# A change to a kernel

A Trainium2 kernel in raw Bass. Each change is traced through the code before it is run; then its result is given, and at the end why.

## The inputs

From the reference program:

~~~python
D_MODEL = 1024
BATCH = 1
SEQ = 256
DEPTH = 2
N_A_LAYERS = DEPTH // 2
N_B_LAYERS = DEPTH - N_A_LAYERS
HEAD_DIM = 64
RWKV_HEADS = D_MODEL // HEAD_DIM
DECAY_LORA = 64
AAA_LORA = 64
GATE_LORA = 160
ATTN_HEADS = D_MODEL // HEAD_DIM
KV_HEADS = 4
GROUP = ATTN_HEADS // KV_HEADS
WINDOW = 128
BLOCK = 128
D_FF = 2816
CONV_WIDTH = 3
RMS_EPS = 1e-6
GN_EPS = 64e-5
NEG_INF = -1e30
N_MIXERS = 2
CHUNK = 128
GMLP_WIDTH = 2 * D_MODEL
GMLP_GROUPS = 8
GMLP_GROUP_DIM = GMLP_WIDTH // GMLP_GROUPS
FOX_HEAD_DIM = 64
FOX_HEADS = D_MODEL // FOX_HEAD_DIM
FOX_WIDTH = FOX_HEADS * FOX_HEAD_DIM
Q_BLOCK = 128
D_FF_2 = 4 * D_MODEL
N_GMLP = (DEPTH + 1) // 2
N_FOX = DEPTH // 2
LN_EPS = 1e-5
_drawn_inputs = setup_inputs
def setup_inputs(seed=0):
    out = dict(first_inputs(seed))
    for name, value in second_inputs(seed + 1).items():
        if name != "x":
            out[name + "_2"] = value
    return out
def setup_inputs(seed=0):
    import zlib
    import numpy as np
    out = dict(_drawn_inputs(seed))
    spreads = {}
    factors = {'w_decay1': 8.0,
     'w_decay2': 8.0,
     'sinks': 5.565,
     'conv_b': 3.408,
     'gmlp_ln_g_2': 8.0,
     'gmlp_ln_b_2': 8.0,
     'fox_q_g_2': 30.947,
     'fox_k_g_2': 33.54,
     'mix_norm_g_2': 5.824,
     'mlp_norm_g_2': 3.805}
    for name, (base, spread) in spreads.items():
        noise = np.random.default_rng([zlib.crc32(name.encode()), seed]).standard_normal(out[name].shape)
        drawn = base * np.exp(spread * noise) if base else spread * noise
        out[name] = __import__('jax').numpy.asarray(drawn.astype(out[name].dtype))
    for name, factor in factors.items():
        out[name] = (out[name] * factor).astype(out[name].dtype)
    return out
~~~

## The kernel

This version passes the check below. Parts that the changes do not touch are left out, as marked.

~~~python
from contextlib import ExitStack
import concourse.bass as bass
from concourse import mybir
ACT = mybir.ActivationFunctionType
ALU = mybir.AluOpType
F32 = mybir.dt.float32
F32R = mybir.dt.float32r
AXX = mybir.AxisListType.X
P = 128
T = 256
NT = T // P
D = 1024
# ... lines 13 to 21 left out
RAW, RING = 6, 3
# ... lines 23 to 36 left out
def weight_stream(A):
    slots, at = [], {}
# ... lines 39 to 43 left out
        at[name] = len(slots)
# ... lines 45 to 61 left out
    phase("kept", [("KEPT",), ("KEPT",)])
# ... lines 63 to 98 left out
def build(nc, A, out):
    slots, at = weight_stream(A)
    special = [n for n, s in enumerate(slots) if s[0] in ("L1A", "L1G", "L2", "G2", "KEPT")]
    def unit0(n):
        return 2 * (n - sum(s < n for s in special))
# ... lines 104 to 106 left out
    with ExitStack() as ctx:
        def sb(name, shape, dt=F32):
            return ctx.enter_context(nc.sbuf_tensor(name, shape, dt))
        def sem(name):
            return ctx.enter_context(nc.semaphore(name))
        x_sb = sb("x_sb", [P, NT, D])
        xs = sb("xs", [P, NT, D])
        raw = sb("raw", [P, RAW, 2048])
        uhi = sb("uhi", [P, RING, 1024], F32R)
        ulo = sb("ulo", [P, RING, 1024], F32R)
# ... lines 117 to 166 left out
        gate_kept = raw[:, at["kept"] % RAW, :].rearrange("p (n c) -> p n c", c=D)
        bonus_kept = raw[:, (at["kept"] + 1) % RAW, :].rearrange("p (n c) -> p n c", c=D)
# ... lines 169 to 175 left out
        def core_at(g):
            return raw[:, :, :].rearrange("p r c -> p (r c)"), 2048 * ((at["v"] + 2 * g) % RAW)
# ... lines 178 to 188 left out
        def core_kept(n, g, name):
# ... lines 190 to 192 left out
            r = S(S_W + 512 * (g + 1), 512) if name == "TT" else                 raw[:, (at["v"] + 2 * g + 1) % RAW, 1536:2048]
            return r.rearrange("p (j u t) -> p j u t", u=2, t=HD)
        def core_u(n):
            return S(S_X + 1024 * n, 1024).rearrange("p (c j i) -> p c j i", c=2, i=HD)
        def core_tok(n, k):
            return S(S_X + 2048 + 2048 * n + 1024 * k, 1024)
        CORE_MM = {"a2": (("AdT", "Ad"),), "a4": (("A2T", "A2"), ("A2T", "Y0")), "a8": (("A4", "A4T"), ("A4T", "Y1")),
                   "x": (("A8T", "Y2"),), "l": (("AoT", "Xn"),), "lz": (("LT", "Z"),),
                   "lw": (("LT", "Z1"),), "z2": (("LT", "Z2"),)}
        TURNED = (0, 0, 4, 0, 4, 4, 0, 0)
        O_SPLITS = [("a2", 0, 1), ("a4", 0, 0), ("a8", 0, 0), ("a8", 0, 1)]
        CORE_NEED = {"a4": ["a2"], "a8": ["a4"], "x": ["a8"], "l": ["x", "sb"], "lz": ["l"], "lw": ["lz"], "z2": ["lw"],
                     "rv": ["sk"], "yk": ["sk"]}
        CORE_TI = {"a4": "a2", "a8": "a4", "lz": "x"}
        CORE_BANKS = {"rs": 1, "u": 1, "sv": 1, "bonus": 1, "kn": 1, "y": 0, "ys": 0, "yk": 0, "a2": 1, "x": 1, "l": 1, "lz": 1, "lw": 1, "z2": 1}
        ti_stages = [st for st in stages if st[0] in ("a2", "a4", "x")]
        ring_bank, ring_use, ring_total, held = {}, {}, [0] * 8, []
        ring_last = [-8, -7, -6, -5, -12, -11, -10, -9]
        for k, st in enumerate(stages):
            if st[0] == "st":
                n = stage_no[("sv", st[1], st[2])]
                ring_bank[k], ring_use[k] = ring_bank[n], ring_use[n]
                held.remove(ring_bank[k][0])
                continue
            free = range(8)
            if k < stage_no[("bonus", 0, 0)] or k > stage_no[("yk", 1, 0)]:
                free = range(4, 8)
            elif k > stage_no[("yk", 0, 0)]:
                free = range(2, 8)
            free = [b for b in free if b not in held and (b >= 4 or st[0] != "sv")]
            ring_bank[k] = sorted(free, key=lambda b: ring_last[b])[0:CORE_BANKS.get(st[0], 2)]
            if st[0] == "sv":
                held.append(ring_bank[k][0])
            ring_use[k] = []
            for b in ring_bank[k]:
                ring_last[b] = k
                ring_total[b] += 1
                ring_use[k].append(ring_total[b])
        head_cols = xs[:, 0, 0:T].rearrange("p (f c) -> p f c", c=32)
        head_rows = xs[:, 1, :].rearrange("p (f c) -> p f c", c=P)
        k_squares = gb[:, 0:2, :].rearrange("p g (f t) -> p (g f) t", t=T)
        def swa_kz(g, u):
            return S(W_KZ).rearrange("p (g u t) -> p g u t", u=2, t=T)[:, g, u, :]
        def fox_z(off):
            return S(off, 4096).rearrange("p (f u t) -> p f u t", u=2, t=T)
        def att_P(h):
            return S(AT_S + 384 * (h % 3), 384)
        def att_PT(h):
            return S(AT_PT + 384 * (h % 2), 384)
        def hid(buf, k):
            return buf[:, 2 * k:2 * k + 2, :]
        def ffn_buf(q):
            return 2 if q == NP1 - 1 else q % 2
# ... lines 246 to 251 stand in the diff
        consts_in = sem("consts_in")
        gb_in = [sem(f"gb_in{i}") for i in range(3)]
        built = sem("built")
        heads_built = sem("heads_built")
        pool_step = sem("pool_step")
        vec_ps = sem("vec_ps")
        vec_done = sem("vec_done")
        x_ready = sem("x_ready")
        x_tok = sem("x_tok")
        half_ps = sem("half_ps")
        x_part = sem("x_part")
        xsq_done = sem("xsq_done")
        xroot_done = sem("xroot_done")
        xscale_done = sem("xscale_done")
        spread_ps = sem("spread_ps")
        spread_done = sem("spread_done")
        scaled_done = sem("scaled_done")
        sq_done = sem("sq_done")
        rms_done = sem("rms_done")
        xs_done = sem("xs_done")
        tr_done = sem("tr_done")
        hT_done = sem("hT_done")
        xhi_done = sem("xhi_done")
        xlo_done = sem("xlo_done")
        hsq_done = sem("hsq_done")
        heps_done = sem("heps_done")
        hrms_done = sem("hrms_done")
        lora2_ps = sem("lora2_ps")
        lora2a_ps = sem("lora2a_ps")
        gpart_done = sem("gpart_done")
        proj_done = sem("proj_done")
        xx_done = sem("xx_done")
        lw_done = sem("lw_done")
        bon_done = sem("bon_done")
        mix_done = sem("mix_done")
        mixhi_done = sem("mixhi_done")
        mixlo_done = sem("mixlo_done")
        lora_ps = sem("lora_ps")
        lora_done = sem("lora_done")
        v_done = sem("v_done")
        rhi_done = sem("rhi_done")
        rlo_done = sem("rlo_done")
        rmix_done = sem("rmix_done")
        ksum_done = sem("ksum_done")
        knorm_done = sem("knorm_done")
        krecip_done = sem("krecip_done")
        omka_done = sem("omka_done")
        dd_done = sem("dd_done")
        ee_done = sem("ee_done")
        ops_done = sem("ops_done")
        core_ps = sem("core_ps")
        moved = [sem(f"moved{b}") for b in range(8)]
# ... lines 304 to 369 left out
        def slot_of(m):
            return unit_slot[m]
# ... lines 372 to 377 left out
        def landed_at(n):
            return 16 * sum(n_dmas(k) for k in range(n % RAW, n + 1, RAW))
        def kind(n):
            return "D" if slots[n][0] in ("D", "DK") else "U"
        def raw_unit(n, j):
            r = raw[:, n % RAW, :]
            if n in O_EARLY:
                r = S((S_X, S_MB)[O_EARLY.index(n)])
            if kind(n) == "D":
                return r[:, 1024 * j:1024 * j + 1024]
            return r.rearrange("p (k c) -> p k c", c=256)[:, :, 128 * j:128 * j + 128]
        O_AHEAD = [unit0(at["o"]) + RING, unit0(at["o"]) + RING + 1]
        EXTRA_FROM = {"ffn0": unit0(at["ffn0"]) + 1, "gd": unit0(at["gd"]) + 3, "fo": unit0(at["fo"]) + 5}
        EXTRA_TO = {"ffn0": unit0(at["gv"]) + 4, "gd": unit0(at["fk"]) + 4, "fo": len(unit_slot)}
        LAST_EXTRA = (unit0(at["ao"]), unit0(at["ffn1"]))
        GD_THIRD = unit0(at["gd"]) + 11
        def home(m):
            if m in O_AHEAD:
                return ("ahead", O_AHEAD.index(m))
            r = m % 6
            zone = [k for k in EXTRA_FROM if EXTRA_FROM[k] <= m < EXTRA_TO[k]]
            if r < 3 or not zone:
                return ("ring", m % RING)
            if r == 5 and (LAST_EXTRA[0] <= m < LAST_EXTRA[1] or zone[0] == "gd" and m < GD_THIRD):
                return ("ring", m % RING)
            return ("extra", r - 3)
        HOME = [home(m) for m in range(len(unit_slot))]
        BEFORE = [max([k for k in range(m) if HOME[k] == HOME[m]], default=None) for m in range(len(unit_slot))]
        def ring_of(m):
            kind_, e = HOME[m]
            if kind_ == "ring":
                return uhi[:, e, :], ulo[:, e, :]
            if kind_ == "extra":
                return more[:, e, 0, :], more[:, e, 1, :]
            return [b[:, 4 * e:4 * e + 4, :].rearrange("p f t -> p (f t)") for b in (xm_hi, xm_lo)]
        def extra_free(act, m):
            if m == EXTRA_FROM["ffn0"]:
                act.wait_ge(y_done, 4)
                act.wait_ge(lo_done, unit0(at["o"]) + 4)
            if m == LAST_EXTRA[1] + 1:
                act.wait_ge(att_on, 4)
            if m == EXTRA_FROM["gd"]:
                act.wait_ge(vln_done, 2)
            if m == GD_THIRD:
                act.wait_ge(prod_done, 2 * NP1 + 4)
            if m == EXTRA_FROM["fo"]:
                act.wait_ge(att_on, 8)
        def ring_unit(buf, m, n):
            r = ring_of(m)[0 if buf is uhi else 1]
            return r if kind(n) == "D" else r.rearrange("p (k c) -> p k c", c=128)
        def split_hi(act, m, i=None):
            if m >= len(unit_slot):
                return
            n, j = slot_of(m)
            k, u = (0, 0) if i is None else (16 * i, 12 * i)
            if n in O_EARLY:
                act.wait_ge(o_in[O_EARLY.index(n)], 16)
            else:
                act.wait_ge(landed[n % RAW], k + landed_at(n))
            if i is None:
                extra_free(act, m)
                if BEFORE[m] is not None:
                    act.wait_ge(unit_done, BEFORE[m] + 1)
# ... lines 441 to 448 stand in the diff
            dve.wait_ge(hi_done, u + m + 1)
            nc.vector.tensor_tensor(ring_unit(ulo, m, n), raw_unit(n, j),
                                    ring_unit(uhi, m, n).bitcast(F32), ALU.subtract).then_inc(lo_done, 1)
        FFN_TAIL = ((8, ((56, 57), (57, 58), (58, 60))), (9, ((60, 61), (61, 62), (62, 64))),
                    (10, ((64, 65), (65, 66), (66, 70))))
        MLP_TAIL = ((12, (54, 58)), (13, (58, 60)), (14, (60, 62)), (15, (62, 68)))
        def split_all(split, eng, m0, units):
            for k in range(*units):
                split(eng, m0 + k)
            return m0 + units[1]
        def mm(o, l, r, start, stop):
            return nc.tensor.matmul(o, l, r, start=start, stop=stop, skip_group_check=True)
# ... lines 461 to 466 stand in the diff
                mm(o, wh, mlo[:, k, :], False, False)
                last = mm(o, wl, mhi[:, k, :], False, k == NF - 1)
            return last.then_inc(unit_done, 1)
        def u_unit_wide(pe, m, o):
            pe.wait_ge(lo_done, m + 1)
            for k in range(NF):
                wh, wl = (b[:, 128 * k:128 * k + 128] for b in ring_of(m))
                mm(o, wh, xn[:, k, :, :].rearrange("p h t -> p (h t)"), k == 0, k == NF - 1)
                last = mm(o[:, 0:T], wl, xn_hi[:, k, :], False, k == NF - 1)
            return last.then_inc(unit_done, 1)
        def u_units_first(pe, m, outs, mhi, mlo, n0, hi_split, lo_split, halfway=None, low_outs=None):
            low_outs = low_outs or outs
            w = [[b.rearrange("p (k c) -> p k c", c=128) for b in ring_of(m + j)] for j in range(2)]
            for k in range(NF):
                if k == NF // 2 and halfway is not None:
                    halfway()
                pe.wait_ge(hi_split, n0 + k + 1)
                if k == 0:
                    pe.wait_ge(lo_done, m + 1)
                mm(outs[0], w[0][0][:, k, :], mhi[:, k, :], k == 0, False)
                mm(outs[0], w[0][1][:, k, :], mhi[:, k, :], False, False)
                if k == 0:
                    pe.wait_ge(hi_done, m + 2)
                mm(outs[1], w[1][0][:, k, :], mhi[:, k, :], low_outs is not outs and k == 0, False)
                if halfway is not None:
                    if k == 0:
                        pe.wait_ge(lo_done, m + 2)
                    mm(outs[1], w[1][1][:, k, :], mhi[:, k, :], False, False)
            if halfway is None:
                pe.wait_ge(lo_done, m + 2)
                for k in range(NF):
                    mm(outs[1], w[1][1][:, k, :], mhi[:, k, :], False, False)
            for j in range(2):
                for k in range(NF):
                    if j == 0:
                        pe.wait_ge(lo_split, n0 + k + 1)
                    last = mm(low_outs[j], w[j][0][:, k, :], mlo[:, k, :], False, k == NF - 1)
                last.then_inc(unit_done, 1)
# ... lines 505 to 510 stand in the diff
            for tok in range(NT):
                t = slice(P * tok, P * tok + P)
                for half in range(2):
                    c = slice(512 * half, 512 * half + 512)
                    if tok == 1 and half == 1 and n is not None:
                        pe.wait_ge(x_ready, n)
                    mm(acc(tok, half, base), lhi[:, t], wh[:, c], first, False)
                    mm(acc(tok, half, base), lhi[:, t], wl[:, c], False, False)
                if n0 is None:
                    for half in range(2):
                        c = slice(512 * half, 512 * half + 512)
                        last = mm(acc(tok, half, base), llo[:, t], wh[:, c], False, final)
            if n0 is not None:
                pe.wait_ge(xlo_done, n0)
                for tok in range(NT):
                    t = slice(P * tok, P * tok + P)
                    for half in range(2):
                        c = slice(512 * half, 512 * half + 512)
                        last = mm(acc(tok, half, base), llo[:, t], wh[:, c], False, final)
            return last.then_inc(unit_done, 1)
        XS_PIECES = [(0, 0), (0, 2), (1, 0), (1, 1), (1, 2)]
        def d_last_pair(pe, m, lhi, llo, base=0, beside=None):
            def products(tok, j, half, final):
                t, c = slice(P * tok, P * tok + P), slice(512 * half, 512 * half + 512)
                wh, wl = (b[:, c] for b in ring_of(m + j))
                mm(acc(tok, half, base), lhi[:, j, t], wh, False, False)
                mm(acc(tok, half, base), lhi[:, j, t], wl, False, False)
                return mm(acc(tok, half, base), llo[:, j, t], wh, False, final)
            for half in range(2):
                for j in range(2):
                    if half == 0:
                        pe.wait_ge(lo_done, m + j + 1)
                    last = products(0, j, half, j == 1)
                last.then_inc(half_ps, 1)
            for half in range(2):
                last = products(1, 0, half, False)
            last.then_inc(unit_done, 1)
            for half in range(2):
                if half and beside is not None:
                    beside()
                products(1, 1, half, True).then_inc((half_ps, unit_done)[half], 1)
        def d_gemm(pe, name, lhi, llo, nk=NF, base=0, before=None, by_token=False, n0=None, beside=None, n=None):
            m0 = unit0(at[name])
            for k in range(nk - 2 if by_token else nk):
                if before is not None:
                    before(k)
                d_unit(pe, m0 + k, lhi[:, k, :], llo[:, k, :], k == 0, k == nk - 1, base=base,
                       n0=None if n0 is None else n0 + k + 1, n=n if k == 0 else None)
            if by_token:
                if before is not None:
                    before(nk - 2)
                d_last_pair(pe, m0 + nk - 2, lhi[:, nk - 2:nk, :], llo[:, nk - 2:nk, :], base, beside)
        block = ctx.enter_context(nc.Block())
        @block.sync
        def _(sp):
            for n in range(NT):
                sp.dma_start(x_sb[:, n, :], A["x"][0][P * n:P * n + P, :]).then_inc(x_in[n], 16)
            def load(n, i=None):
                s = slots[n]
                if s[0] == "KEPT":
                    return
                if n >= RAW:
                    o = n - RAW
                    if o in special:
                        sp.wait_ge(*[(lora_ps, 2), (lora2_ps, 4), (lora_ps, 4), (gate_ps, 2), (y_done, 4),
                                      (y_done, 4)][special.index(o)])
                        if slots[o][0] == "L2":
# ... lines 578 to 583 stand in the diff
                        sp.dma_start(S((S_X, S_MB)[e]).rearrange("p (t c) -> p t c", c=1024),
                                     s[1][s[2]:s[2] + 256, s[3]:s[3] + 1024].rearrange("(t p) c -> p t c", p=P))\
                            .then_inc(o_in[e], 16)
                        return
                    if n in O_PIECES:
                        for g in range(2):
                            k = stage_no[("z2", 1, g)]
                            for b, use in zip(ring_bank[k], ring_use[k]):
                                sp.wait_ge(moved[b], use)
                        for q in range(4):
                            late = stage_no[("z2", 1, 1)] + 2 * (4 * O_PIECES.index(n) + q) + 2
                            sp.wait_ge(core_ps, min(late, len(stages)))
                            c = slice(256 * q, 256 * q + 256)
                            sp.dma_start(raw[:, n % RAW, :].rearrange("p (t c) -> p t c", c=1024)[:, :, c],
                                         s[1][s[2]:s[2] + 256, c].rearrange("(t p) c -> p t c", p=P))\
                                .then_inc(landed[n % RAW], 16)
                        return
                dst = raw[:, n % RAW, :]
                done = landed[n % RAW]
                step = 0
                if i is not None:
                    step = i * ((slots[n + RAW][2] - s[2]))
                if s[0] == "U":
                    sp.dma_start(dst.rearrange("p (k c) -> p k c", c=256),
                                 s[1].rearrange("(k p) c -> p k c", p=P)[:, :, bass.ds(s[2] + step, 256)])\
                        .then_inc(done, 16)
                elif s[0] == "D":
                    src = s[1][bass.ds(s[2] + step, 256), s[3]:s[3] + 1024]
                    sp.dma_start(dst.rearrange("p (t c) -> p t c", c=1024), src.rearrange("(t p) c -> p t c", p=P))\
                        .then_inc(done, 16)
                elif s[0] == "DK":
                    sp.dma_start(dst.rearrange("p (t c) -> p t c", c=512),
                                 s[1][s[2]:s[2] + 512, :].rearrange("(t p) c -> p t c", p=P)).then_inc(done, 16)
                elif s[0] == "L1A":
                    v = dst[:, 0:1024].rearrange("p (k c) -> p k c", c=128)
                    for j, w in enumerate((A["w_decay1"], A["a1"])):
                        sp.dma_start(v[:, :, 64 * j:64 * j + 64], w[0].rearrange("(k p) c -> p k c", p=P))\
                            .then_inc(done, 16)
                elif s[0] == "L1G":
                    sp.dma_start(dst[:, 0:1280].rearrange("p (k c) -> p k c", c=160),
                                 A["g1"][0].rearrange("(k p) c -> p k c", p=P)).then_inc(done, 16)
                elif s[0] == "L2":
                    sp.dma_start(dst[0:64, 0:1024], A["w_decay2"][0]).then_inc(done, 16)
                    sp.dma_start(dst[64:128, 0:1024], A["a2"][0]).then_inc(done, 16)
                elif s[0] == "G2":
                    sp.dma_start(dst[:, 0:1024], A["g2"][0][0:128, :]).then_inc(done, 16)
                    for i in range(4):
                        c = 512 * (i % 2)
                        sp.dma_start(dst[32 * i:32 * i + 32, 1024:1536], A["g2"][0][128:160, c:c + 512])\
                            .then_inc(done, 16)
            def ffn_stream(n0, head, body_slots, iters, total):
                for n in range(n0, n0 + head):
                    load(n)
                with sp.Fori(0, iters) as i:
# ... lines 638 to 643 left out
            ffn_stream(at["ffn0"], 2, RAW, 4, 3 * NP1)
            for n in range(at["kvd"], at["ffn1"]):
                load(n)
            ffn_stream(at["ffn1"], 2, RAW, 4, 3 * NP1)
            for n in range(at["gv"], at["mlp0"]):
                load(n)
            ffn_stream(at["mlp0"], 1, RAW, 4, 2 * NP2)
            for n in range(at["fk"], at["mlp1"]):
                load(n)
            ffn_stream(at["mlp1"], 1, RAW, 4, 2 * NP2)
            for n, s, v, c in ((0, x_tok, 8, slice(0, D)), (1, x_part, 16, slice(0, 512)), (1, x_ready, 8, slice(512, D))):
                sp.wait_ge(s, v)
                sp.dma_start(out[0][P * n:P * n + P, c], x_sb[:, n, c]).then_inc(out_done, 16)
            sp.wait_ge(out_done, 48)
# ... lines 658 to 660 left out
        def _(pool):
# ... lines 662 to 678 left out
                for i in range(4):
                    keep(head_rows[32 * i:32 * i + 32, 2 * i:2 * i + 2, :].rearrange("p e (u c) -> p e u c", c=HD),
                         [[-2, 2], [-1, 2], [0, HD]], 0, 1, ALU.is_equal)
            nc.gpsimd.memset(ident[:, :], 0.0)
            nc.gpsimd.memset(epsc[:, 0:1], RMS_EPS)
            nc.gpsimd.memset(epsc[:, 1:2], GN_EPS)
            nc.gpsimd.memset(epsc[:, 2:3], LN_EPS)
            nc.gpsimd.memset(epsc[:, 3:4], 0.0)
            step(nc.gpsimd.memset(hT[:, :, 0:1], 0.0))
            keep(ident[:, :], [[-1, P]], 0, 1, ALU.not_equal, 1.0)
            pool.sem_inc(built, 1)
            cw = A["conv_w"].rearrange("l j (f p) -> (l j f) p", p=P)
            rows = [(stg[0:8, 1, :], A["w_decay0"].rearrange("l (f p) -> (l f) p", p=P)),
                    (stg[8:16, 1, :], A["a0"].rearrange("l (f p) -> (l f) p", p=P)),
                    (stg[16:24, 1, :], A["k_k"].rearrange("l (f p) -> (l f) p", p=P)),
                    (stg[24:32, 1, :], A["k_a"].rearrange("l (f p) -> (l f) p", p=P)),
                    (stg[32:40, 1, :], A["r_k"].rearrange("l (f h) i -> (l f) (h i)", h=2)),
                    (stg[40:56, 1, :], A["mix_norm_g_2"].rearrange("l (f p) -> (l f) p", p=P)),
                    (stg[56:72, 1, :], A["mlp_norm_g_2"].rearrange("l (f p) -> (l f) p", p=P)),
                    (stg[72:80, 1, :], A["kv_g"].rearrange("(f p) -> f p", p=P)),
                    (stg[80:81, 1, 0:64], A["fox_q_g_2"]), (stg[80:81, 1, 64:128], A["fox_q_g_2"]),
                    (stg[81:82, 1, 0:64], A["fox_k_g_2"]), (stg[81:82, 1, 64:128], A["fox_k_g_2"]),
                    (stg[:, 2, :], cw[0:128, :]), (stg[:, 3, :], cw[128:256, :]), (stg[0:8, 4, :], cw[256:264, :]),
                    (stg[8:96, 4, :], A["conv_b"].rearrange("l (f p) -> (l f) p", p=P))]
            assert len(rows) == NCONST
            for d_, s_ in rows:
                pool.dma_start(d_, s_).then_inc(consts_in, 16)
            nc.gpsimd.memset(ones[:, :], 1.0)
            nc.gpsimd.memset(bones[:, :], 0.0)
            blocks = gb[:, 0, 0:512].rearrange("p (k t) -> p k t", t=P)
            nc.gpsimd.memset(blocks, 1.0)
            step(nc.gpsimd.memset(gb[:, 1, 0:T], 1.0))
            nc.gpsimd.memset(gb[:, 1, 0:T].rearrange("p (c t) -> p c t", t=HD)[:, :, 0:1], 0.0)
            step(nc.gpsimd.memset(causal[:, :], 1.0))
            nc.gpsimd.memset(bones[0:64, 0:64], 1.0)
            step(nc.gpsimd.memset(bones[64:128, 64:128], 1.0))
            keep(causal[:, :], [[1, P]], 0, -1)
            for k in (0, 1):
                keep(blocks[:, k, :], [[1, P]], -1, -1)
            keep(blocks[:, 1, :].rearrange("p (b r) -> p b r", r=16), [[-16, 8], [0, 16]], 0, 1)
            keep(blocks[:, 2, :].rearrange("p (b r) -> p b r", r=16), [[16, 8], [0, 16]], -1, -1)
            for h in range(2):
                r = slice(64 * h, 64 * h + 64)
                nc.gpsimd.tensor_copy(tm[r, 0, :], causal[r, r])
                nc.gpsimd.tensor_copy(tm[r, 1:4, :], blocks[r, 0:3, r])
                last = nc.gpsimd.tensor_copy(tm[r, 4, :], ident[r, r])
            step(last)
            pool.sem_inc(built, 1)
            pool.wait_ge(tr_done, 4)
            head_selectors()
            pool.sem_inc(heads_built, 1)
            def row(dst, src, s):
                n = src.shape[-1]
# ... lines 732 to 737 stand in the diff
            row(gb[:, 0, :], g[0, 1:2, :], gb_in[0])
            pool.wait_ge(x_ready, 1)
            row(gb[:, 1, :], g[0, 3:4, :], gb_in[1])
            row(gb[:, 0, :], g[1, 1:2, :], gb_in[0])
            row(gb[:, 2, :], g[1, 3:4, :], gb_in[2])
            pool.wait_ge(tr_done, 4 * 3)
            kz = S(W_KZ).rearrange("p (g u t) -> p g u t", u=2, t=T)
            step(nc.gpsimd.memset(kz[0:64, :, 1, :], 0.0))
            step(nc.gpsimd.memset(kz[64:128, :, 0, :], 0.0))
            pool.sem_inc(kz_built, 1)
            step(nc.gpsimd.memset(S(AT_MASK, 384), 0.0))
            for o in (0, 256):
                keep(S(AT_MASK + o, P), [[-1, P]], 0, 1, fill=-1e30)
            keep(S(AT_MASK + 128, P), [[1, P]], -1, -1, fill=-1e30)
            pool.dma_start(S(AT_SINK, H), A["sinks"][0:1, :].to_broadcast([P, H])).then_inc(aux_in, 16)
            pool.sem_inc(mask_done, 1)
            pool.wait_ge(x_ready, 3)
            pool.dma_start(S(G_W, 1024).rearrange("p (g s) -> p g s", s=P),
                           A["gmlp_w_s_2"][0].rearrange("g t s -> t g s")).then_inc(aux_in, 16)
            pool.dma_start(S(G_BS, 1024), A["gmlp_b_s_2"].rearrange("a g t -> a (g t)").to_broadcast([P, 1024]))\
                .then_inc(aux_in, 16)
            pool.wait_ge(unit_done, unit0(at["gv"]) + 1)
            pool.dma_start(S(G_LG, 2048), A["gmlp_ln_g_2"][0:1, :].to_broadcast([P, 2048])).then_inc(aux_in, 16)
            pool.dma_start(S(G_LB, 2048), A["gmlp_ln_b_2"][0:1, :].to_broadcast([P, 2048])).then_inc(aux_in, 16)
            pool.wait_ge(tr_done, 4 * 7)
            pool.dma_start(S(F_WF, 128).rearrange("p (k h) -> p k h", h=H),
                           A["fox_w_in_2"][0].rearrange("(k p) c -> p k c", p=P)[:, :, 4096:4112])\
                .then_inc(aux_in, 16)
            bf = A["fox_b_f_2"].rearrange("a (j u) -> u j a", u=2)
            for u in range(2):
                pool.dma_start(S(F_BF, 1)[8 * u:8 * u + 8, :], bf[u], allow_slow_non_contiguous=True)\
                    .then_inc(aux_in, 16)
            pool.wait_ge(aux_in, 16 * 8)
            nc.gpsimd.tensor_copy(S(F_WP, 128).rearrange("p (k u j) -> p k u j", u=2, j=8),
                                  S(F_WF, 128).rearrange("p (k j u) -> p k u j", u=2, j=8)).then_inc(wf_done, 1)
            pool.wait_ge(wf_done, 1)
            qz, kz = fox_z(F_QZ), fox_z(F_KZ)
            for z, fill in ((kz, 0.0), (qz, 1.0)):
                if fill:
                    pool.wait_ge(tr_done, 4 * 8)
                step(nc.gpsimd.memset(z[0:64, :, 1, :], fill))
                step(nc.gpsimd.memset(z[64:128, :, 0, :], fill))
            pool.sem_inc(kz_built, 1)
            step(nc.gpsimd.memset(S(AT_MASK, 384), 0.0))
            for o in (0, 256):
                keep(S(AT_MASK + o, P), [[-1, P]], 0, 1, fill=-3e38)
            pool.sem_inc(mask_done, 1)
            pool.wait_ge(cum_done, 1)
            for u in range(2):
                pool.dma_start(kz[64 * (1 - u):64 * (1 - u) + 1, :, u, :],
                               S(F_CUM, T)[8 * u:8 * u + 8, :]).then_inc(cum_in, 16)
        @block.tensor
        def _(pe):
# ... lines 791 to 860 left out
            l1a, l2, l1g = (raw[:, n % RAW, :] for n in special[0:3])
            pe.wait_ge(landed[special[0] % RAW], landed_at(special[0]))
# ... lines 863 to 879 left out
            pe.wait_ge(landed[special[1] % RAW], landed_at(special[1]))
# ... lines 881 to 891 left out
            pe.wait_ge(landed[special[2] % RAW], landed_at(special[2]))
# ... lines 893 to 903 left out
            pe.wait_ge(landed[special[3] % RAW], landed_at(special[3]))
            pe.wait_ge(lora_done, 3)
            pe.wait_ge(proj_done, 12)
            g2 = raw[:, special[3] % RAW, :]
# ... lines 908 to 1062 left out
            for tok in range(NT):
# ... lines 1064 to 1068 left out
                for j in range(5):
                    if j % 4 == 0:
                        pe.wait_ge(xlo_done, 4 * tok + (4 if j else 2))
                    if tok == 0:
                        pe.wait_ge(lo_done, m + j + 1)
# ... lines 1074 to 1131 left out
            for e in range(4):
                pe.wait_ge(lo_done, m + e + 1)
# ... lines 1134 to 1359 left out
        def _(act):
# ... lines 1361 to 1438 left out
                    if after is not None and q in after:
                        after[q]()
            proj_q = [0]
            def ends(name, nk=NF):
                upto(unit0(at[name]) + nk + (2 if name == "o" else 4))
            act.wait_ge(built, 1)
            warm(ACT.Sqrt)
            for tok in range(NT):
                act.wait_ge(x_in[tok], 16)
                rms(0, tok)
            act.wait_ge(vec_done, 1)
            for b in range(4):
                act.wait_ge(tr_done, b + 1)
                for f in range(2):
                    A_(hT[:, 2 * b + f, 1:T + 1], turned(0, 2 * b + f), ACT.Copy,
                       scale=col(V_NORM + 2 * b + f)).then_inc(hT_done, 1)
            for f in range(NF):
                if f % 4 == 0:
                    upto(f // 4 + 1)
                act.wait_ge(rmix_done, f + 1)
                A_(xn_hi[:, f, :], f3(S(S_W))[:, f, :], ACT.Copy).then_inc(rhi_done, 1)
            upto(3)
            act.wait_ge(lora_ps, 2)
            A_(lh[0:64, :], bank(7, T)[0:64, :], ACT.Tanh).then_inc(lora_done, 1)
            A_(lh[64:128, :], bank(7, T)[64:128, :], ACT.Copy).then_inc(lora_done, 1)
            def mixhi(k, src, dst):
                act.wait_ge(mix_done, k)
                A_(dst[:, :, :], f3(S(src)), ACT.Copy).then_inc(mixhi_done, 1)
            proj("r", f3(S(S_R)), after={1: lambda: mixhi(1, S_MA, xm_hi), 2: lambda: warm(ACT.Sigmoid)})
            act.wait_ge(vec_done, 2)
            for j, (dst, b0) in enumerate(((S_W, V_W0), (S_A, V_A0))):
                for q in range(4):
                    act.wait_ge((lora2_ps, lora2a_ps)[j], q + 1)
                    for t in range(2):
                        last = A_(f3(S(dst))[:, 2 * q + t, :], bank(4 * (1 - j) + q, T, T * t), ACT.Sigmoid,
                                  bias=col(b0 + 2 * q + t))
                    last.then_inc(proj_done, 1)
                    proj_q[0] += 1
            act.wait_ge(lora_ps, 3)
            A_(tg0, bank(4, T), ACT.Sigmoid).then_inc(lora_done, 1)
            act.wait_ge(lora_ps, 4)
            A_(lh[:, :], bank(5, T), ACT.Copy).then_inc(gpart_done, 1)
            mixhi(3, S_K, xn_hi)
            act.wait_ge(lora_ps, 5)
            A_(tg1, bank(6, T), ACT.Sigmoid).then_inc(lora_done, 1)
            def decays():
                act.wait_ge(dd_done, 1)
                A_(S(S_X), S(S_MA), ACT.Exp, scale=-KAPPA)
                A_(eS, eS, ACT.Exp, scale=-KAPPA)
                act.wait_ge(dd_done, 2)
                A_(S(S_MB), S(S_MB), ACT.Exp, scale=-KAPPA)
            def decays_back():
                step(A_(S(S_MA), S(S_MA), ACT.Exp, scale=KAPPA))
# ... lines 1492 to 1497 stand in the diff
            decays()
            decays_back()
            act.wait_ge(built, 2)
            act.wait_ge(mixlo_done, 2)
            proj("k", f3(S(S_K)), squares=k_squares, square_cols=V_KK, after={2: gates})
            warm(ACT.Sqrt)
            upto(19)
            act.wait_ge(ksum_done, 1)
            A_(k_norm, k_norm, ACT.Sqrt).then_inc(knorm_done, 1)
# ... lines 1507 to 1512 stand in the diff
                A_(S(S_MA, 1024), acc(n), ACT.Square).then_inc(ysq_done, 1)
            def gn_root(n):
                act.wait_ge(yvar_done, n + 1)
                A_(stat[:, 32:48], stat[:, 16:32], ACT.Sqrt, bias=epsc[:, 1:2], scale=1.0 / HD).then_inc(ystd_done, 1)
            def gated_hi(tok):
                for b in range(2):
                    act.wait_ge(tr_done, 4 + 2 * tok + b + 1)
                    A_(xn_hi[:, 4 * b:4 * b + 4, P * tok:P * tok + P],
                       bank(b).rearrange("p (f t) -> p f t", t=P), ACT.Copy).then_inc(xhi_done, 2)
            core_act = {"a2": ("A2",), "a4": ("A4",), "a8": ("A8T",), "l": ("LT",)}
            for k, (name, i, g) in enumerate(stages):
                if name not in (*core_act, "rv", "tok", "u", "bonus"):
                    continue
                if (name, i, g) == ("u", 2, 0):
                    gn_root(0)
                act.wait_ge(core_ps, k + 1)
                if name == "l":
                    act.wait_ge(ti_done, ti_stages.index(("x", i, g)) + 1)
                if name == "rv" and i == 0:
                    act.wait_ge(lo_done, unit0(at["o"]) + 2)
                if name == "tok" and i == 1:
                    act.wait_ge(lo_done, unit0(at["o"]) + 4)
                if name == "bonus":
                    A_(sm[:, 16:48], bank(ring_bank[k][0], 32), ACT.Copy).then_inc(bon_done, 1)
                    act.sem_inc(moved[ring_bank[k][0]], 1)
                    continue
                for q, b in enumerate(ring_bank[k]):
                    o = bank(b)
                    if name in core_act:
                        if q == len(core_act[name]):
                            break
                        ins = A_(core_buf(g, core_act[name][q]), by_head(o), ACT.Copy)
                    elif name == "rv":
                        ins = A_(core_u(i)[:, q, 4 * g:4 * g + 4, :], by_head(o[:, 0:256]), ACT.Copy)
                    elif name == "tok" and g == 0:
                        v, w = by_pair(core_tok(i, 0)[:, 512 * q:512 * q + 512]), by_pair(o)
                        A_(v[:, :, 0, :], w[:, :, 0, :], ACT.Copy)
                        A_(v[0:64, :, 1, :], w[64:128, :, 1, :], ACT.Copy)
                        ins = A_(v[64:128, :, 1, :], w[0:64, :, 1, :], ACT.Copy)
                    elif name == "tok":
                        ins = A_(core_tok(i, g)[:, 512 * q:512 * q + 512], o, ACT.Copy)
                    else:
                        ins = A_(core_u(i // 2)[:, i % 2, 4 * g:4 * g + 4, :], by_head(o[:, 0:256]), ACT.Copy)
                    ins.then_inc(moved[b], 1)
                if (name, i, g) == ("l", 1, 0):
                    gn_square(0)
                if (name, i, g) in O_SPLITS:
                    upto(unit0(at["o"]) + 1 + O_SPLITS.index((name, i, g)))
                if (name, i, g) == ("u", 3, 0):
                    gated_hi(0)
            upto(29)
            act.wait_ge(core_ps, len(stages))
# ... lines 1565 to 1640 left out
            for tok in range(NT):
# ... lines 1642 to 1645 left out
                act.sem_inc(proj_done, 1)
# ... lines 1647 to 1784 left out
            act.sem_inc(flog_ev, 1)
# ... lines 1786 to 1819 left out
        def _(dve):
# ... lines 1821 to 1855 left out
            def spread_out(k, n):
                dve.wait_ge(spread_ps, k)
                step(copy(tokscale[:, :], bank(3 + TURNED[n], T)))
                dve.sem_inc(spread_done, 1)
            def scaled(dst, src):
                return TT(f3(dst), f3(src), tokscale[:, :].unsqueeze(1).to_broadcast([P, 2, T]), ALU.mult)
            def split_x(s, g, hi=xn_hi, lo=xn_lo):
                for b in range(4):
                    dve.wait_ge(xhi_done, 8 * s + 2 * b + 2)
                    for f in range(2):
                        src, h, l = turned(s - (s > 2), 2 * b + f), hi[:, 2 * b + f, :].bitcast(F32), lo[:, 2 * b + f, :]
                        if g is None:
                            TT(l, src, h, ALU.subtract).then_inc(xlo_done, 1)
                        else:
                            STT(l, src, col(g + 2 * b + f), h, ALU.mult, ALU.subtract).then_inc(xlo_done, 1)
# ... lines 1871 to 1905 left out
            l1a = raw[:, special[0] % RAW, :].rearrange("p (s k c) -> p s k c", s=2, c=P)
            dve.wait_ge(landed[special[0] % RAW], landed_at(special[0]))
# ... lines 1908 to 1912 left out
            for b in range(4):
                dve.wait_ge(hT_done, 2 * b + 2)
                last = TT(f3(S(S_X))[:, 2 * b:2 * b + 2, :], hT[:, 2 * b:2 * b + 2, 0:T],
                          hT[:, 2 * b:2 * b + 2, 1:T + 1], ALU.subtract)
# ... lines 1917 to 1926 left out
            def mixlo(k, src, hi, lo):
                dve.wait_ge(mixhi_done, k)
                TT(lo[:, :, :], f3(S(src)), hi[:, :, :].bitcast(F32), ALU.subtract).then_inc(mixlo_done, 1)
            mix(0, S_W, rmix_done)
            for f in range(NF):
# ... lines 1932 to 1934 left out
                TT(xn_lo[:, f, :], f3(S(S_W))[:, f, :], xn_hi[:, f, :].bitcast(F32), ALU.subtract)\
# ... lines 1936 to 1970 left out
            step(TT(eS, gend[:, :, 0:3], gmid[:, :, 0:3], ALU.subtract))
            TT(eS, eS, gmid[:, :, 1:4], ALU.add)
            dve.wait_ge(mixlo_done, 1)
            TT(S(S_MA).rearrange("p (k t) -> p k t", t=HD), G4,
               sm[:, 48:80].unsqueeze(2).to_broadcast([P, 4 * NF, HD]), ALU.subtract).then_inc(dd_done, 1)
            dve.wait_ge(dd_done, 1)
            dve.wait_ge(lora_ps, 4)
            step(TT(S(S_MB), S(S_MA), S(S_W), ALU.subtract))
            dve.sem_inc(dd_done, 1)
# ... lines 1980 to 2016 left out
            dve.wait_ge(lo_done, 24)
# ... lines 2018 to 2021 left out
            def center(n):
# ... lines 2023 to 2028 left out
                TT(h16(xs[:, n, :]), h16(v), b16(mean), ALU.subtract).then_inc(vc_done, 1)
# ... lines 2030 to 2064 left out
            def gated_lo(tok, b):
                dve.wait_ge(xhi_done, 4 * tok + 2 * b + 2)
                c = slice(P * tok, P * tok + P)
                TT(xn_lo[:, 4 * b:4 * b + 4, c], bank(b).rearrange("p (f t) -> p f t", t=P),
                   xn_hi[:, 4 * b:4 * b + 4, c].bitcast(F32), ALU.subtract).then_inc(xlo_done, 2)
# ... lines 2070 to 2237 left out
            def hid_lo(HP, buf, k):
                dve.wait_ge(hhi_done, k + HP + 1)
                TT(hid(xm_lo, buf), S(C_H, 512).rearrange("p (f t) -> p f t", t=T), hid(xm_hi, buf).bitcast(F32),
                   ALU.subtract).then_inc(hlo_done, 1)
# ... lines 2242 to 2261 left out
            def attention(a, name, fox):
# ... lines 2263 to 2285 left out
                def half_lo(s):
                    for b in range(2):
                        dve.wait_ge(att_ohi, 4 * a + 2 * s + b + 1)
                        f = 4 * s + 2 * b
                        TT(xn_lo[:, f:f + 2, :], f3(bank(2 * s + b)), xn_hi[:, f:f + 2, :].bitcast(F32),
                           ALU.subtract).then_inc(att_olo, 1)
# ... lines 2292 to 2396 left out
            def mlp(l):
                m0, HP0 = unit0(at[f"mlp{l}"]), 2 * NP1 + NPG + l * NP2
                def square(q):
# ... lines 2400 to 2405 left out
                    dve.sem_inc(sum_done, 1)
# ... lines 2407 to 2508 left out
~~~

## The check

Each version is built for the chip and then run in the instruction-level simulator with its race detector on. The run must end, and the outputs must be finite and agree with the reference within bounds. A version can fail by a data race, a semaphore race, a deadlock, NaN or inf, wrong values, a read of memory that it has not written, or a refusal by the build. The simulator fills memory that was never written with NaN and refuses most reads of bytes that still belong to an earlier tile.

## Change 1, to the kernel above

~~~diff
--- before.py
+++ after.py
@@ -246,6 +246,7 @@
         landed = [sem(f"landed{i}") for i in range(RAW)]
         hi_done = sem("hi_done")
         lo_done = sem("lo_done")
+        pool_lo = sem("pool_lo")
         unit_done = sem("unit_done")
         x_in = [sem(f"x_in{n}") for n in range(NT)]
         gains_in = sem("gains_in")
@@ -441,8 +442,23 @@
             else:
                 act.wait_ge(unit_done, u + m - 5)
             nc.scalar.activation(ring_unit(uhi, m, n), raw_unit(n, j), ACT.Copy).then_inc(hi_done, 1)
+        POOL_UNITS = (9, 12, 15, 18, 21)
+        def wait_lo(eng, m):
+            n = sum(k <= m for k in POOL_UNITS)
+            if n and m < 24:
+                eng.wait_ge(pool_lo, n)
+        def pool_split(pool, m):
+            n, j = slot_of(m)
+            pool.wait_ge(hi_done, m + 1)
+            nc.gpsimd.tensor_tensor(ring_unit(ulo, m, n), raw_unit(n, j),
+                                    ring_unit(uhi, m, n).bitcast(F32), ALU.subtract).then_inc(pool_lo, 1)
         def split_lo(dve, m, i=None):
             if m >= len(unit_slot):
+                return
+            if m in POOL_UNITS:
+                dve.wait_ge(hi_done, m + 1)
+                dve.wait_ge(lo_done, m)
+                dve.sem_inc(lo_done, 1)
                 return
             n, j = slot_of(m)
             u = 0 if i is None else 12 * i
@@ -461,6 +477,8 @@
         def u_unit(pe, m, o, mhi, mlo, i=None):
             u = 0 if i is None else 12 * i
             pe.wait_ge(lo_done, u + m + 1)
+            if i is None:
+                wait_lo(pe, m)
             for k in range(NF):
                 wh, wl = (b[:, 128 * k:128 * k + 128] for b in ring_of(m))
                 mm(o, wh, mhi[:, k, :], k == 0, False)
@@ -505,6 +523,8 @@
         def d_unit(pe, m, lhi, llo, first, final, i=None, base=0, n0=None, n=None):
             u = 0 if i is None else 12 * i
             pe.wait_ge(lo_done, u + m + 1)
+            if i is None:
+                wait_lo(pe, m)
             wh, wl = ring_of(m)
             if n0 is not None:
                 pe.wait_ge(xhi_done, n0)
@@ -578,6 +598,8 @@
                             sp.wait_ge(lora2a_ps, 4)
                     else:
                         sp.wait_ge(lo_done, (0 if i is None else 12 * i) + unit0(o) + 2)
+                        if i is None:
+                            wait_lo(sp, unit0(o) + 1)
                     if n in O_EARLY:
                         e = O_EARLY.index(n)
                         sp.wait_ge((ksum_done, ops_done)[e], 1)
@@ -732,6 +754,8 @@
                 pool.dma_start(dst, src.to_broadcast([P, n])).then_inc(s, 16)
             g = A["norm_g"]
             row(gb[:, 2, :], A["gn_b"][0:1, :], gb_in[2])
+            for m in POOL_UNITS:
+                pool_split(pool, m)
             pool.wait_ge(gnb_done, 2)
             row(gb[:, 2, :], A["gn_g"][0:1, :], gb_in[2])
             pool.wait_ge(tr_done, 4 * 2)
@@ -1492,6 +1516,7 @@
                 act.sem_inc(ee_done, 1)
             def gates():
                 act.wait_ge(lo_done, unit0(at["kept"] - RAW) + 2)
+                wait_lo(act, unit0(at["kept"] - RAW) + 1)
                 for tok in range(NT):
                     act.wait_ge(gate_ps, tok + 1)
                     A_(gate_kept[:, tok, :], acc(tok), ACT.Copy).then_inc(gate_done, 1)
@@ -1507,6 +1532,7 @@
             upto(24)
             act.wait_ge(unit_done, 24)
             act.wait_ge(lo_done, unit0(at["kept"] + 1 - RAW) + 2)
+            wait_lo(act, unit0(at["kept"] + 1 - RAW) + 1)
             for tok in range(NT):
                 A_(bonus_kept[:, tok, :], acc(tok), ACT.Copy).then_inc(v_done, 1)
             def gn_square(n):
~~~

### Trace

**Step 1: the hunks in order.**
- Hunk 1 adds a semaphore `pool_lo`.
- Hunk 2 adds `POOL_UNITS = (9, 12, 15, 18, 21)`, `wait_lo` and `pool_split` (GpSimd reads `raw` and `uhi`, writes `ulo`, increments `pool_lo`). `split_lo` now only waits and increments `lo_done` for those units.
- Hunks 3 and 4 add `wait_lo(pe, m)` to `u_unit` and `d_unit` when `i is None`.
- Hunk 5 adds `wait_lo(sp, unit0(o) + 1)` before a `raw` slot is reloaded.
- Hunk 6 puts the five `pool_split` calls after the `gn_b` row and before `pool.wait_ge(gnb_done, 2)`.
- Hunks 7 and 8 add `wait_lo(act, ...)` before `gate_kept` and before `bonus_kept`, both of which live in `raw`.

**Step 2: what `lo_done` now means.** For m=9 the Vector queue runs `dve.wait_ge(hi_done, 10)`, `dve.wait_ge(lo_done, 9)`, then `dve.sem_inc(lo_done, 1)`. Could the bare increment overtake a subtract still in flight? The wait for 9 says that units 0 to 8 have completed, so the count goes 9 to 10 in order. For m=12 and m=21 the same holds with 12 to 13 and 21 to 22. The increments have one order, so this is no semaphore race. The consequence matters, though: `lo_done >= m + 1` no longer says that unit m's `raw` bytes have been read or its `ulo` written. Every wait on `lo_done` that covers one of the five units needs `pool_lo` or a chain through something that waited for it, unless the accesses behind it have another order.

**Step 3: the GpSimd instruction.** Operands are `raw` and `uhi`, with output `ulo`, all in SBUF and none in PSUM. The op is an elementwise subtract on the same partitions, so one Q7 core never reads what another wrote. The Trainium skill warns that consecutive Pool instructions are no barrier between cores, but each of the five splits is ordered by `hi_done`. The counts 1 to 5 of `pool_lo` come from five instructions in one queue.

**Step 4: ring reuse.** All five units have m % 3 = 0 and lie before the extra zones, so `HOME` is ring place 0.
- First, m=9: `hi_done >= 10` follows `unit_done >= BEFORE[9] + 1 = 7`, so unit 6 has left `ulo` place 0 before the Pool write.
- Middle, m=15: `unit_done >= 13` says unit 12 was multiplied.
- Last, m=21: `unit_done >= 19` covers unit 18.

In the other direction, unit 24 overwrites `uhi` place 0 after `unit_done >= 22`, and the PE finished unit 21 only after its `wait_lo` for 5. Both directions close.

**Step 5: the PE consumers.** `u_unit` for m=8 counts n=0 and waits for nothing more. m=9 and m=10 wait for 1, m=15 waits for 3. `d_unit` for m=18 waits for 4, m=21 for 5. `d_last_pair` has no new wait; if `v` uses it, its units are 22 and 23, and `d_unit(21)` earlier in the same queue already waited for 5. `u_units_first` also lacks the wait. It takes per-block counts such as `rhi_done`, which fits units 0 and 1. Its call sites for this phase are left out, so nothing is claimed from them.

**Step 6: deadlock.** Pool reaches the splits after `tr_done >= 4`, the head selectors and one row DMA. None of those depends on units 9 to 21. Each split needs `hi_done`, at most 22, which needs `unit_done >= 19`, so the PE needs `pool_lo` 4, from split 18, earlier in the same Pool queue. Split 18 needs unit 15 multiplied, hence `pool_lo` 3, and so on down to unit 9, which needs no Pool split. No cycle appears. The delayed `gn_g` row still waits for `gnb_done`, whose writers are left out; the printed lines show no need for it before unit 21.

**Step 7: reloads and kept tensors.** `load` passes the slot's last unit: units 8 and 9 give `wait_lo(sp, 9)`, count 1; units 20 and 21 give count 5; units 22 and 23 also 5. For units from 24 on no wait is added, but those reuse no Pool unit's `raw` bytes directly. `KEPT` slots return early in `load`, and ACT guards them: `gates` and the `bonus_kept` copy both gain `wait_lo`. These writes are ordered after the Pool reads. ACT had to issue the matching `split_hi` for the existing `lo_done` wait, so no new cycle arises.

**Step 8: the remaining waits on `lo_done`.** ACT's `lo_done` waits for `o` come after `act.wait_ge(unit_done, 24)`, which follows the PE's wait for `pool_lo` 5, so they are ordered. On the Vector queue there is also:

`dve.wait_ge(lo_done, 24)`

No `wait_lo(dve, 23)` follows. What does it guard? By unit count, r is 0 to 7, k is 8 to 15 and v is 16 to 23, so 24 is the end of the v splits. `core_at(g)` places the core buffers in `raw` at `2048 * ((at["v"] + 2 * g) % RAW)`, the v slots themselves. For g=1 that is the third v slot, units 20 and 21. Unit 21 is kind "D" with j=1, columns 1024 to 2047 of that slot, inside the region from which the core buffers of g=1 are cut.

**Step 9: does anything else order the Pool read of unit 21?** `lo_done` 24 needs `hi_done` 24. Splitting unit 23 waited for `unit_done >= BEFORE[23] + 1 = 21`, meaning unit 20 finished, and the PE had then waited only for `pool_lo` 4. The placeholder for unit 21 waits for `hi_done` 22, not for Pool. So `lo_done` can reach 24 with Pool still reading unit 21's `raw` bytes. Before the change the wait covered Vector's own reads and was enough; now it leaves out one reader.

A Vector write that also waits for `core_ps` would be safe if the PE runs core stages after v, since the PE waited for 5. In that case the explicit wait for 24 would be nearly redundant, which suggests writes that rely on it alone. The lines after it (2018 to 2021) and the stage loop are left out, so the write itself is not seen.

**Step 10: weighing.** Numerics, ring reuse, PE reads, reloads and queue order all close. The one place that does not is `dve.wait_ge(lo_done, 24)`, a guard of the `raw` bytes under the core buffers that no longer covers the Pool read of unit 21. If a Vector write there has no other order, the race detector would report it between GpSimd's read and that write. No wrong value or hang is expected ahead of it. The forecast is a data race, held with moderate confidence because the guarded writes are not printed.

Verdict before the run: it fails with a data race (chance of passing: 45 in 100).

### Result

The version passed the check. It also gave the right result on a Trainium2 chip.

## Why change 1 passed

A near version failed with a semaphore race:

~~~text
SemaphoreRace: DVE (I-12036) increments semaphore 107:lo_done from 9 to 10 and is not ordered after SP (I-76)'s wait for it >= 8, which can be met by DVE (I-12019) (incremented it to 8) and also by this update: on hardware the wait may pass after either.
~~~

From that version to this one:

~~~diff
--- before.py
+++ after.py
@@ -458,4 +458,5 @@
             if m in POOL_UNITS:
                 dve.wait_ge(hi_done, m + 1)
+                dve.wait_ge(lo_done, m)
                 dve.sem_inc(lo_done, 1)
                 return
~~~

The riskiest place is the bare `dve.sem_inc(lo_done, 1)` for a Pool unit. The Trainium skill's PSUM page says that a sequencer only waits for earlier instructions to be dispatched, so such an increment can fire while an engine instruction is still in flight.

For m=9, `dve.wait_ge(lo_done, m)` holds it until the count is 9, so the subtracts of units 0 to 8 have landed. The same line orders units 12, 15, 18 and 21.

The near version lacks only that line, and its message names the pair: the increment from 9 to 10 (I-12036) is not ordered after SP's wait for >= 8 (I-76), which I-12019 can also meet. The wait is likely `load`'s `unit0(o) + 2` for units 6 and 7. An early increment could stand in for a subtract, and SP would reload `raw` bytes still being read. That harm on a chip was not run. The rule comes from the message and that page.

Pool's own reads and writes are covered by `pool_lo`. The PE waits in `u_unit` and `d_unit`, SP in `load`, and ACT before both kept copies. Splitting unit 24 needs `unit_done` 22, after the PE used unit 21.

The trace in hindsight. Step 9 went wrong. It showed correctly that `dve.wait_ge(lo_done, 24)` does not cover Pool's read of unit 21, then assumed that a Vector write into those bytes had no other order. No such write is printed, and step 9 itself named the order that would make it safe: a write that follows a PE core stage comes after `d_unit(21)`'s `wait_lo(pe, 21)`, which needs `pool_lo` 5. "Nearly redundant, which suggests writes that rely on it alone" is a guess from a leftover wait; a wait can be redundant.

The printed code pointed to a pass. Apart from `u_units_first`, whose call sites are left out, every printed reader of the five units closes, as steps 4 to 7 found, and ACT's `bonus_kept` writes follow `unit_done` 24. That core-stage order is the likely protection; the run does not name it.

Step 2 had found the real risk and its closing line. It spoke of increments arriving in order, without naming the wait at stake, SP's for 8.

To carry over. When a placeholder increment on the issuing queue replaces a compute instruction's completion increment, check that it waits for the full earlier count, or is otherwise ordered after each wait that did not count it or after the increments which that wait counted, and that every wait meant to cover the moved work also waits on its new semaphore. An uncovered wait is a fault only when an access behind it has no other order.
